# A change to a kernel

A Trainium2 kernel in raw Bass. Each change is traced through the code before it is run; then its result is given, and at the end why.

## The inputs

From the reference program:

~~~python
D_MODEL = 1024
BATCH = 1
SEQ = 512
DEPTH = 1
MIX_WIDTH = D_MODEL
DA_HEADS = 4
DA_QK_DIM = 64
DA_V_DIM = 2 * DA_QK_DIM
DA_WIDTH = DA_HEADS * DA_V_DIM
RET_HEADS = 4
RET_QK_DIM = 64
RET_V_DIM = 2 * RET_QK_DIM
RET_WIDTH = RET_HEADS * RET_V_DIM
Q_BLOCK = 128
RET_CHUNK = 128
EPS = 1e-6
DA_Q_COLS = DA_HEADS * 2 * DA_QK_DIM
DA_K_COLS = DA_HEADS * 2 * DA_QK_DIM
DA_V_COLS = DA_WIDTH
DA_G_COLS = DA_WIDTH
RET_Q_COLS = RET_HEADS * RET_QK_DIM
RET_K_COLS = RET_HEADS * RET_QK_DIM
RET_V_COLS = RET_WIDTH
RET_G_COLS = RET_WIDTH
IN_WIDTH = DA_Q_COLS + DA_K_COLS + DA_V_COLS + DA_G_COLS + RET_Q_COLS + RET_K_COLS + RET_V_COLS + RET_G_COLS
DEPTH_2 = 2
N_MIXERS = 2
N_MLSTM_LAYERS = (DEPTH_2 + N_MIXERS - 1) // N_MIXERS
N_ATTN_LAYERS = DEPTH_2 // N_MIXERS
MLSTM_HEADS = 4
MLSTM_QK_DIM = D_MODEL // (2 * MLSTM_HEADS)
MLSTM_V_DIM = D_MODEL // MLSTM_HEADS
MLSTM_CHUNK = 128
MLSTM_N_GATES = 4 * MLSTM_HEADS
FGATE_BIAS_LO = 3.0
FGATE_BIAS_HI = 6.0
def setup_inputs(seed=0):
    out = dict(first_inputs(seed))
    for name, value in second_inputs(seed + 1).items():
        if name != "x":
            out[name + "_2"] = value
    return out
def setup_inputs(seed=0):
    import zlib
    import numpy as np
    out = dict(_drawn_inputs(seed))
    spreads = {}
    factors = {'q_norm_w': 5.575,
     'k_norm_w': 6.895,
     'lambda_q1': 27.403,
     'lambda_k2': 3.135,
     'subln_w': 5.984,
     'norm_ffn_w_2': 3.168,
     'norm_final_w_2': 8.049,
     'mlstm_norm_w_2': 5.407,
     'attn_sink_2': 64.0,
     'attn_w_in_2': 3.0,
     'attn_w_out_2': 2.986}
    for name, (base, spread) in spreads.items():
        noise = np.random.default_rng([zlib.crc32(name.encode()), seed]).standard_normal(out[name].shape)
        drawn = base * np.exp(spread * noise) if base else spread * noise
        out[name] = __import__('jax').numpy.asarray(drawn.astype(out[name].dtype))
    for name, factor in factors.items():
        out[name] = (out[name] * factor).astype(out[name].dtype)
    return out
~~~

## The kernel

This version passes the check below. Parts that the changes do not touch are left out, as marked.

~~~python
import concourse.bass as bass
from concourse import mybir
ALU = mybir.AluOpType
ACT = mybir.ActivationFunctionType
F32 = mybir.dt.float32
F32R = mybir.dt.float32r
I32 = mybir.dt.int32
AX_X = mybir.AxisListType.X
S = 512
D = 1024
KT = 8
EPS = 1e-6
# ... lines 13 to 125 left out
        self.e, self.sems, self.met = e, sems, {}
    def wait_ge(self, name, value):
        if value > self.met.get(name, 0):
            self.met[name] = value
            self.e.wait_ge(self.sems[name], value)
class Tile:
    def __init__(self, kind, i, j, u, bank, base, after):
        self.kind, self.i, self.j, self.u, self.bank, self.base, self.after = kind, i, j, u, bank, base, after
# ... lines 134 to 136 left out
        self.slot, self.before, self.held, self.ring, self.seven = {}, {}, {}, 0, {}
# ... lines 138 to 162 left out
    def tile(self, kind, i, j, u, bank, base):
        t = Tile(kind, i, j, u, bank, base, self.bank.get(bank, ()))
        self.freed[FREED[kind]] = n = self.freed.get(FREED[kind], 0) + 1
        t.freed = (FREED[kind], n)
        self.bank[bank] = (t.freed,)
        self.tiles.append(t)
        return len(self.tiles) - 1
# ... lines 170 to 508 left out
def blocks_kernel(nc, A, out):
# ... lines 510 to 533 left out
    FT = sb("FT", [128, NFT, S])
# ... lines 535 to 545 left out
    sems = Sems()
# ... lines 547 to 602 left out
    def a_at(n):
        if n // 2 % 4 in (1, 2):
            return slice(0, 384)
        return slice(256 * (n % 2), 256 * (n % 2) + 256)
# ... lines 607 to 623 left out
    def seven_b(q, k):
        if q in (1, 4, 6):
            d, c = {1: (k, slice(0, 256)), 4: (4 + k, slice(0, 256)), 6: (4 + k, slice(256, 512))}[q]
# ... lines 627 to 633 left out
    def w_block(j, q):
# ... lines 635 to 637 left out
        r = slice(512 * q, min(512 * q + 512, n))
# ... lines 639 to 642 left out
    def c128(i):
        return slice(128 * i, 128 * i + 128)
# ... lines 645 to 656 left out
    def tensor_program(e):
# ... lines 658 to 672 left out
        def turn(b, src):
# ... lines 674 to 676 left out
        def spread(b, rc):
            return turn(b, lambda i: rc[:, i:i + 1].to_broadcast([128, 128]))
# ... lines 679 to 703 left out
        def fm(t, s):
            T = tiles[t]
            c = slice(128 * T.u, 128 * T.u + 128)
# ... lines 707 to 724 left out
        def tm(t, s):
# ... lines 726 to 728 left out
            w = slice(0, 256)
# ... lines 730 to 734 left out
        def mixed(t, k):
            T = tiles[t]
            c = slice(128 * T.u, 128 * T.u + 128)
# ... lines 738 to 761 left out
        def seven(j, q, bank, after, base):
# ... lines 763 to 769 left out
            for k in range(4):
# ... lines 771 to 774 left out
                o, c = region(bank, q), slice(128 * k, 128 * k + 128)
# ... lines 776 to 778 left out
        def dn(t, a, s):
            T = tiles[t]
            l, half, d = T.i
            c = slice(128 * T.u, 128 * T.u + 128)
# ... lines 783 to 807 left out
        def qk3(x):
            p.wait_ge("q2n", x + 1)
            free_misc(("qk3", x))
            turn(7, lambda i: FT[:, x % 2, c128(i)]).then_inc(sems["mpe"], 1)
        def hs(g):
            p.wait_ge("hv", g + 1)
            free_misc(("hs", g))
            turn(7, lambda i: FT[:, 10 + g % 2, c128(i)]).then_inc(sems["mpe"], 1)
        def sc(n):
# ... lines 817 to 820 left out
            for m in range(2):
                r = slice(64 * m, 64 * m + 64)
                t = mm3(PS[:, d_bank(n) + m, :], (FR[r, q, c128(qt)], FR[r, q + 1, c128(qt)]), (FR[r, k, :], FR[r, k + 1, :]), True, True)
                t.then_inc(sems["sc"], 1)
        def tn(n):
# ... lines 826 to 828 left out
            turn(4, lambda i: FT[:, 4 + n % 3, c128(i)]).then_inc(sems["tn"], 1)
# ... lines 830 to 836 left out
        def rs(n):
# ... lines 838 to 841 left out
            rows = [slice(64 * m, 64 * m + 64) for m in range(2)]
# ... lines 843 to 887 left out
        def a1(n):
# ... lines 889 to 893 left out
            kk = slice(k0 * 128, k1 * 128)
            rows = [slice(64 * m, 64 * m + 64) for m in range(2)]
# ... lines 896 to 922 left out
        def last():
            j = len(chunks) - 2
            def tile(th, u, ks):
                c, b = slice(256 * th, 256 * th + 256), 4 + 2 * th + u
                for f in ks:
                    a, k = divmod(f, 6)
                    h, lo = hid_slot(f)
                    cc = slice(u * 128, u * 128 + 128)
                    p.wait_ge("wl", wl(j + a, k))
                    t = mm3(PS[:, b, 0:256], (w_of(WHB, j + a, k, cc), w_of(WLB, j + a, k, cc)), (FR[:, h, c], FR[:, lo, c]),
                            f == 0, f == FH - 1)
                if f == FH - 1:
                    t.then_inc(sems["last"], 1)
# ... lines 936 to 975 left out
    def scalar_program(e):
# ... lines 977 to 1014 left out
        def prologue():
            e.dma_start(SM[:, 0:8], A["small"][:, 0:8]).then_inc(sems["n1"], 16)
            for n in range(2):
                cut = slice(256 * GROUPS[n][0], 256 * GROUPS[n][1])
# ... lines 1019 to 1022 left out
            for n, (a, b) in enumerate(GROUPS):
                cut = slice(256 * a, 256 * b)
# ... lines 1025 to 1157 left out
        def pa(hd, kt):
            n = 4 * hd + kt
            p.wait_ge("acol", 1)
            for d in range(2):
                p.wait_ge(f"nm{d}", 16 * (hd + 1))
                rest = slice(128 * kt + 128, 512) if d == 0 else slice(0, 128 * kt)
# ... lines 1164 to 1192 left out
        def bs(l, i):
            p.wait_ge("su", plain_end[l])
            p.wait_ge("xn", 8 * l + (i + 1 if i < 4 else 8))
            d, c = (slice(i, i + 1) if i < 4 else slice(4, 8)), slice(256, 512) if i == 5 else slice(0, 256)
# ... lines 1197 to 1234 left out
        def last():
# ... lines 1236 to 1240 left out
            for n, (th, u) in enumerate(((0, 0), (0, 1), (1, 0), (1, 1))):
                c = slice(256 * th, 256 * th + 256)
# ... lines 1243 to 1252 left out
    def vector_program(e):
# ... lines 1254 to 1293 left out
        def prologue():
# ... lines 1295 to 1298 left out
            for n, (a, b) in enumerate(GROUPS):
                cut = slice(256 * a, 256 * b)
# ... lines 1301 to 1411 left out
        def bs(l, i):
            p.wait_ge("bsh", 6 * l + i + 1)
            d, c = (slice(i, i + 1) if i < 4 else slice(4, 8)), slice(256, 512) if i == 5 else slice(0, 256)
# ... lines 1415 to 1561 left out
        def gt(n):
            F = lambda i: FT[:, i, :]
            B, Aa, M, NM, m = F(1), F(2), F(3), F(4), F(5)
            ones = [ONE[r, 0:1].to_broadcast([32, S]) for r in (slice(64, 96), slice(96, 128))]
# ... lines 1566 to 1612 left out
                p.wait_ge(f"nm{d}", 16 * (hd + 1))
                a = acol[:, kt * 64 + 32 * d + hd:kt * 64 + 32 * d + hd + 1]
                p.wait_ge("pg", 2 * (n - 2) + d + 1)
                tri = CO[:, K_TF:K_TF + 128] if d == 0 else CO[:, K_TB:K_TB + 128]
                stt(FT[:, 2 * (n % 2) + d, c128(kt)], FT[:, 8 + d, c128(kt)], a, tri, ALU.add, ALU.add).then_inc(sems["pt"], 1)
        def pb(hd, kt):
            n = 4 * hd + kt
            p.wait_ge("ap", n + 1)
            p.wait_ge("op", 8 * (hd - 1))
            for d in range(2):
                p.wait_ge("pex", 2 * n + d + 1)
                w = slice(128 * kt, 512) if d == 0 else slice(0, 128 * kt + 128)
                stt(FP[:, gt_slot(hd, kt + d), w], FT[:, 2 * (n % 2) + d, w], rcol[1][:, kt:kt + 1], PS[:, 2 + n % 2, w],
                    ALU.mult, ALU.mult).then_inc(sems["pg"], 1)
        def op(hd, i):
            n = 4 * hd + i
            q = n % 4
            p.wait_ge("op", 2 * n + 2)
            for d in range(2):
                ts(o_ng[q][:, d:d + 1], PS[:, 4 + d, 256:257], -1.0, ALU.mult)
            link(ts(o_dn[q][:, 0:1], PS[:, 4, 256:257], 0.0, ALU.add))
            linked()
            for d in range(2):
                em = ecol[:, i * 64 + 32 * d + hd:i * 64 + 32 * d + hd + 1]
                link(ts(o_dn[q][:, d:d + 1], PS[:, 4 + d, 256:257], o_ng[q][:, d:d + 1], ALU.max, em, ALU.max))
            linked()
            link(e.reciprocal(o_rn[q], o_dn[q]))
            linked()
            x = FT[:, 4 + q, 0:256]
            p.wait_ge("tm", n - 3)
            link(ts(x, PS[:, 4, 0:256], o_rn[q][:, 0:1], ALU.mult))
            linked()
            stt(x, PS[:, 5, 0:256], o_rn[q][:, 1:2], x, ALU.mult, ALU.add).then_inc(sems["opev"], 1)
        def on(hd, i):
            n = 4 * hd + i
            p.wait_ge("osq", n + 1)
            ts(o_me[n % 4], o_ss[n % 4], 1.0 / 256, ALU.mult, EPS, ALU.add).then_inc(sems["ome"], 1)
        def om(hd, i):
            n = 4 * hd + i
            p.wait_ge("onp", n + 1)
            x = FT[:, 4 + n % 4, 0:256]
            ts(x, x, o_pw[n % 4], ALU.mult).then_inc(sems["om"], 1)
        def mt(hd, i):
            n = 4 * hd + i
            p.wait_ge("tm", n + 1)
            p.wait_ge("gsc", 2 * hd + 2)
            o = G[:, 2 * hd:2 * hd + 2, c128(i)]
            tt(o, PS[:, 6, 0:256].rearrange("p (u n) -> p u n", u=2), o, ALU.mult).then_inc(sems["mtev"], 1)
        def tab(n):
            F = lambda i: FT[:, 8 + i, :]
            c1, c2 = 6.28125, 0.0019350051879882812
            c3 = 6.283185307179586 - c1 - c2
            p.wait_ge("tabd", n if n < 9 else 8)
            if n == 0:
                p.wait_ge("pos", 16)
                e.tensor_copy(F(0), F(3).bitcast(I32)).then_inc(sems["tabd"], 1)
            elif n == 1:
                ts(F(0), F(0), CO[:, K_FREQ:K_FREQ + 1], ALU.mult).then_inc(sems["tabd"], 1)
            elif n == 2:
                ts(F(1), F(0), 0.15915494309189535, ALU.mult, MAGIC, ALU.add).then_inc(sems["tabd"], 1)
            elif n == 3:
                ts(F(1), F(1), -MAGIC, ALU.add).then_inc(sems["tabd"], 1)
            elif n in (4, 5, 6):
                stt(F(0), F(1), -(c1, c2, c3)[n - 4], F(0), ALU.mult, ALU.add).then_inc(sems["tabd"], 1)
            elif n == 7:
                ts(F(0), F(0), 3.1415925, ALU.min, -3.1415925, ALU.max).then_inc(sems["tabd"], 1)
            elif n == 11:
                p.wait_ge("taba", 1)
                link(ts(FT[:, 1, :], FT[:, 1, :], CO[:, K_SGN:K_SGN + 1], ALU.mult))
            elif n == 12:
                p.wait_ge("taba", 2)
                link(tt(F(1), F(2), F(2), ALU.mult))
            elif n == 13:
                linked()
                link(ts(FT[:, 0, :], F(1), -2.0, ALU.mult, 1.0, ALU.add))
        def rq(x):
            f, g = FT[:, 2 + x % 2, :], FT[:, 4 + x % 2, :]
            if x == 0:
                rb(3)
                linked()
# ... lines 1693 to 1699 stand in the diff
            tt(f, f, g, ALU.add).then_inc(sems["ropd"], 1)
        def rr(x):
            p.wait_ge("rh", x + 1)
            split_low(FT[:, 2 + x % 2, :], a_slot(x)).then_inc(sems["ropr"], 1)
        def a1(n):
            pr, qb, g = n // 8, n // 2 % 4, n % 2
            w = 128 * (min(qb + 2, 4) - max(qb - 1, 0))
            mo = K_BAND + (128 if qb == 0 else 0)
            if n == 0:
                p.wait_ge("sm", 16)
                link(ts(nsk, SM[:, C_SINK:C_SINK + 16], -1.0, ALU.mult))
                linked()
            p.wait_ge("at", 2 * n - 4)
            for u in range(2):
                hq = (2 * (pr // 2) + u) * 4 + (pr % 2) * 2 + g
                p.wait_ge("sc", 48 + 2 * (n + 1 if a_at(n).stop == 256 else n) + u + 1)
                e.tensor_tensor_reduce(
                    out=FT[:, 6 + 2 * (n % 3) + u, 0:w], in0=PS[:, 2 + u, a_at(n)], in1=CO[:, mo:mo + w], scale=1.0,
                    scalar=nsk[:, hq:hq + 1], op0=ALU.add, op1=ALU.min, accum_out=a_nm[n % 4][:, u:u + 1]).then_inc(sems["scev"], 1)
        def a2(n):
            qb = n // 2 % 4
            w = 128 * (min(qb + 2, 4) - max(qb - 1, 0))
            q = n % 4
            p.wait_ge("a2", 2 * n + 2)
            link(e.reciprocal(a_rd[q], a_sm[q]))
            linked()
            for u in range(2):
                x = FT[:, 6 + 2 * (n % 3) + u, 0:w]
                i = ts(x, x, a_rd[q][:, u:u + 1], ALU.mult)
            i.then_inc(sems["a2n"], 1)
        def last():
            half = [slice(0, 256), slice(256, 512)]
            def add(th, u):
                n = 2 * th + u
                x = XT[:, 6 + u, half[th]]
                p.wait_ge("last", (1, 2, 3, 4)[n])
                tt(x, x, PS[:, 4 + n, 0:256], ALU.add).then_inc(sems["finx"], 1)
            def scale(th):
                p.wait_ge("c1", th + 1)
                ts(f_m[th], PS[:, 2 * th, 0:2], 1.0 / D, ALU.mult, EPS, ALU.add).then_inc(sems["finc"], 1)
            def store(th, *cuts):
                p.wait_ge("c2", th + 1)
                for lo, hi in cuts:
                    p.wait_ge("fin6", 6)
                    if hi > 6:
                        p.wait_ge("finm", 2 * th + hi - 6)
                    y = G[:, lo:hi, half[th]]
                    r = PS[:, 2 * th, 128:384].unsqueeze(1).to_broadcast([128, hi - lo, 256])
                    tt(y, y, r, ALU.mult).then_inc(sems["fout"], 1)
            add(0, 0)
            add(0, 1)
            scale(0)
            add(1, 0)
            store(0, (0, 4))
            add(1, 1)
            store(0, (4, 6), (6, 8))
            scale(1)
            store(1, (0, 1), (1, 3), (3, 5), (5, 7), (7, 8))
        steps = {"ts": tsum, "vs": sums, "s2": s2, "s3": s3, "s5": s5, "s6": s6, "fmul": fmul, "xn": xn, "bs": bs, "th": th,
                 "v": w_parts, "ev": ev, "fl": fl, "nc": norm_col, "nb": norm_bcast, "small": small, "qk2": qk2, "qk2b": qk2b,
                 "qk4": qk4, "sc": sc, "wt": wt, "hc": hc, "hv": hv, "hs": hs, "rs": rs, "dc": dc,
                 "mix": mix, "gs": gs, "gt": gt, "pa": pa, "pb": pb, "op": op, "on": on, "om": om, "mt": mt, "tab": tab,
                 "rq": rq, "rr": rr, "a1": a1, "a2": a2, "last": last}
        prologue()
        for u in units:
            if u[0] in steps:
                steps[u[0]](*u[1:])
    def gpsimd_program(e):
        p = Prog(e, sems)
        def rpow(o, i, n):
            return e.tensor_tensor(o, i, MH[:, 0:n], ALU.pow)
        def norm_col(n):
            p.wait_ge("mdv", P.used["nc", n] + 1)
            rpow(rcol[n], mcol[n], 4).then_inc(sems["rc"], 1)
        def qk2(x):
            p.wait_ge("q2e", x + 1)
            rpow(q_p[x % 2], q_m[x % 2], 8).then_inc(sems["q2p"], 1)
        def hc(g):
            p.wait_ge("hme", g + 1)
            rpow(h_p[g], h_m[g], 4).then_inc(sems["hp"], 1)
# ... lines 1780 to 1783 left out
            p.wait_ge("vs", 2 * m - 1)
            e.dma_start(s1, c[:, 1536:2048], accum_op=ALU.add).then_inc(sems["s1d"], 16)
            p.wait_ge("ng", m + 1)
            e.dma_start(s3, c[:, 1024:1536], accum_op=ALU.add).then_inc(sems["s3d"], 16)
        def on(hd, i):
            n = 4 * hd + i
            p.wait_ge("ome", n + 1)
            rpow(o_pw[n % 4], o_me[n % 4], 1).then_inc(sems["onp"], 1)
        def a1(n):
            pr, qb, g = n // 8, n // 2 % 4, n % 2
            w = 128 * (min(qb + 2, 4) - max(qb - 1, 0))
            p.wait_ge("ropd", 1)
            p.wait_ge("at", 2 * n - 4)
            p.wait_ge("scev", 48 + 1)
            for u in range(2):
                hq = (2 * (pr // 2) + u) * 4 + (pr % 2) * 2 + g
                e.tensor_copy(FT[:, 6 + 2 * (n % 3) + u, w:w + 1], nsk[:, hq:hq + 1]).then_inc(sems["snk"], 1)
        def last():
            for th in range(2):
                p.wait_ge("finc", th + 1)
                rpow(f_rc[th], f_m[th], 2).then_inc(sems["fino"], 1)
        e.memset(MH[:, :], -0.5).then_inc(sems["mh"], 1)
        p.wait_ge("mh", 1)
        steps = {"ws": ws, "nc": norm_col, "qk2": qk2, "hc": hc, "on": on, "a1": a1, "last": last}
        for u in units:
            if u[0] in steps:
                steps[u[0]](*u[1:])
    def sync_program(e):
        p = Prog(e, sems)
        def load_weights(j):
            ap, nk, wdt = chunks[j]
            if j not in P.seven:
                p.wait_ge("wl", P.read(j - 2))
                if j - 2 in P.seven:
                    p.wait_ge("vs", 2 * P.seven[j - 2] + 2)
                    p.wait_ge("ng", P.seven[j - 2] + 1)
                e.dma_start(RAW[:, j % 2, 0:nk * wdt], ap).then_inc(sems[f"wd{j % 2}"], 16)
                return
            m = P.seven.get(j - 2)
            for name, i, b in (("wb2", 2, 3), ("wd", 0, 2), ("wb3", 3, 4)):
                if m is not None:
                    p.wait_ge("wl", P.split[j - 2, {"wb2": 0, "wd": 4, "wb3": 5}[name]])
                    p.wait_ge("vs", 2 * m + 1 if i == 2 else 2 * m + 2 if i == 0 else 0)
                    p.wait_ge("ng", m + 1 if i == 0 else 0)
                elif i < P.parts(j - 2):
                    p.wait_ge("wl", P.split[j - 2, min(b, P.parts(j - 2)) - 1])
                c = slice(512 * i, 512 * b)
                e.dma_start(RAW[:, j % 2, c], ap[:, c]).then_inc(sems[f"{name}{j % 2}"], 16)
        def prologue():
            for n, (a, b) in enumerate(GROUPS):
                cut = slice(256 * a, 256 * b)
                e.dma_start(XT[:, a:b, :], xv[:, a:b, :]).then_inc(sems[f"x{n}"], 16)
                if n >= 2:
                    e.dma_start(RAW[:, 0, cut], chunks[0][0][:, cut]).then_inc(sems[f"u{n}"], 16)
                e.dma_start(RAW[:, 1, cut], chunks[1][0][:, cut]).then_inc(sems[f"v{n}"], 16)
            e.dma_start(SM[:, 8:NSMALL], A["small"][:, 8:NSMALL]).then_inc(sems["sm"], 16)
            e.dma_start(CO[:, :], A["const"]).then_inc(sems["co"], 16)
        def w_parts(j, q):
            nxt = j + 1
            if q == 0 and nxt < len(chunks):
                load_weights(nxt)
        def strips():
            e.dma_start(STR[:, :], A["dist"][:, 0:896]).then_inc(sems["st0"], 16)
            e.dma_start(DIST[:, 0:1152], A["dist"]).then_inc(sems["st1"], 16)
        def gt(n):
            if n == 8:
                p.wait_ge("gtn", 1)
                e.dma_start(ROWS, FT[0:64, 4, :]).then_inc(sems["rows"], 16)
        def rows(hd):
            p.wait_ge("rows", 16)
            p.wait_ge("pex", 8 * hd)
            p.wait_ge("acol", 1)
            for d in range(2):
                r = 32 * d + hd
                e.dma_start(FT[:, 8 + d, :], ROWS[r:r + 1, :].to_broadcast([128, S])).then_inc(sems[f"nm{d}"], 16)
        def pos():
            e.dma_start(FT[:, 11, :].bitcast(I32), A["pos"]).then_inc(sems["pos"], 16)
        def ev(t):
            T = tiles[t]
            if T.kind == "rope":
# ... lines 1864 to 1872 stand in the diff
            for n, (th, lo, hi) in enumerate(cuts):
                c = slice(256 * th, 256 * th + 256)
                p.wait_ge("fout", n + 1)
                e.dma_start(oo[:, lo:hi, c], G[:, lo:hi, c]).then_inc(sems["out"], 16)
            p.wait_ge("out", 16 * 8)
        steps = {"w": w_parts, "strips": strips, "gt": gt, "rows": rows, "pos": pos, "ev": ev, "last": last}
        prologue()
        load_weights(2)
        for u in units:
            if u[0] in steps:
                steps[u[0]](*u[1:])
    with nc.Block() as block:
        @block.sync
        def _(e):
            sync_program(e)
        @block.scalar
        def _(e):
            scalar_program(e)
        @block.vector
        def _(e):
            vector_program(e)
        @block.gpsimd
        def _(e):
            gpsimd_program(e)
        @block.tensor
        def _(e):
            tensor_program(e)
def lay_out(inputs):
    import numpy as np
    f = np.float32
    a = {k: np.asarray(v) for k, v in inputs.items()}
    def pack(w, blocks):
        w = w.reshape(w.shape[0] // 128, 128, w.shape[1] // 128, 128)[:, :, blocks, :]
        k, p, n, c = w.shape
        w = w.reshape(k, p, n // 2, 2, c).transpose(2, 1, 0, 3, 4)
        return np.ascontiguousarray(w).reshape(n // 2, p, k * 256)
    b1 = [12, 13, 14, 15, 24, 25, 26, 27, 8, 9, 10, 11, 0, 4, 1, 5, 2, 6, 3, 7, 16, 17, 18, 19, 20, 21, 22, 23]
    m = a["mlstm_w_in_2"][0]
    bm = []
    for h in range(4):
        bm += [16 + 2 * h, 17 + 2 * h, 8 + 2 * h, 9 + 2 * h, h, 4 + h]
    mg = np.zeros((1024, 128), f)
    bg = np.zeros((128,), f)
    for to, of in ((0, 0), (64, 4), (32, 8), (96, 12)):
        mg[:, to:to + 4] = m[:, 3072 + of:3072 + of + 4]
        bg[to:to + 4] = a["mlstm_b_gate_2"][0][of:of + 4]
    mg = np.ascontiguousarray(mg.reshape(8, 128, 128).transpose(1, 0, 2)).reshape(1, 128, 1024)
    aw = a["attn_w_in_2"][0]
    order = []
    for mm_ in range(2):
        for g in range(4):
            order += [(2 * mm_) * 4 + g, (2 * mm_ + 1) * 4 + g]
    qcols = np.concatenate([np.arange(h * 64, h * 64 + 64) for h in order])
    aw = aw[:, np.concatenate([np.arange(1024, 1536), qcols])]
    fi = a["ffn_w_in_2"]
    def pairs(l):
        w = pack(fi[l], fblocks)
        v = w.reshape(22, 128, 2, 4, 2, 128).transpose(0, 1, 4, 2, 3, 5).reshape(22, 128, 2048)
        return np.concatenate([w[:PLAIN], v[PLAIN:]])
    fo = a["ffn_w_out_2"]
    fblocks = [x for j in range(22) for x in (j, 22 + j)]
    oa, ob = [], []
    for l in range(2):
        for half in range(2):
            w = fo[l][half * 1408:(half + 1) * 1408]
            oa.append(pack(w[:768], list(range(8))))
            ob.append(pack(w[768:], list(range(8))))
    def col(w):
        return w.reshape(-1, 128).T
    def rep(w):
        return np.broadcast_to(w.reshape(1, -1), (128, w.size))
    small = np.concatenate([
        col(a["norm_w"][0]), col(a["norm_mix_w_2"][0]), col(a["norm_mix_w_2"][1]), col(a["norm_ffn_w_2"][0]),
        col(a["norm_ffn_w_2"][1]), col(a["norm_final_w_2"]), col(a["mlstm_norm_w_2"][0]),
        np.tile(a["q_norm_w"][0], 2)[:, None], np.tile(a["k_norm_w"][0], 2)[:, None], a["subln_w"][0][:, None],
        bg[:, None], rep(a["lambda_q1"][0]), rep(a["lambda_k1"][0]), rep(a["lambda_q2"][0]), rep(a["lambda_k2"][0]),
        rep(a["ret_decay_fwd"][0]), rep(a["ret_decay_bwd"][0]), rep(a["attn_sink_2"][0])], axis=1)
    assert small.shape == (128, NSMALL)
    p = np.arange(128)[:, None]
    q = np.arange(128)[None, :]
    ident = np.eye(128, dtype=f)
    tf = np.where(q >= p, 0.0, NEG)
    tb = np.where(q <= p, 0.0, NEG)
    band = np.concatenate([np.where(q >= p, 0.0, -NEG), np.zeros((128, 128)), np.where(q <= p, 0.0, -NEG)], axis=1)
    swap = np.arange(128) ^ 32
    perm = ident[swap]
    gs = np.stack([(np.arange(128) < 64), (np.arange(128) >= 64)], axis=1).astype(f)
    inv = (f(10000.0) ** (-(np.arange(32, dtype=f) / f(32)))).astype(f)
    freq = np.tile(inv, 4)[:, None]
    sgn = np.where((np.arange(128) % 64) < 32, -1.0, 1.0)[:, None]
    const = np.concatenate([ident, tf, tb, band, perm, gs, freq, sgn], axis=1).astype(f)
    assert const.shape == (128, NCONST)
    d = np.arange(896)[None, :] - p - 384
    mid = d[:, 384:512]
    dist = np.concatenate([np.abs(d), np.maximum(mid, 0), np.maximum(-mid, 0)], axis=1).astype(f)
    aout = a["attn_w_out_2"][0][qcols]
    return {
        "xT": np.ascontiguousarray(a["x"][0].T),
        "small": np.ascontiguousarray(small),
        "const": const,
        "dist": dist,
        "pos": np.ascontiguousarray(np.broadcast_to(a["positions_2"][0][None, :], (128, 512))),
        "w_in": pack(a["w_in"][0], b1),
        "w_out": pack(a["w_out"][0], list(range(8))),
        "m_gate": mg,
        "m_in": pack(m[:, :3072], bm),
        "m_out": pack(a["mlstm_w_out_2"][0], list(range(8))),
        "f_in": np.concatenate([pairs(l) for l in range(2)]),
        "f_oa": np.concatenate(oa),
        "f_ob": np.concatenate(ob),
        "a_in": pack(aw, [0, 4, 2, 3, 5, 1, 6, 7, 8, 9, 10, 11]),
        "a_out": pack(aout, list(range(8))),
    }
def kernel(**inputs):
    import numpy as _np
    import concourse.bacc as _bacc
    from concourse import mybir as _mybir
    from concourse.bass_utils import run_bass_kernel_spmd as _run
    nc = _bacc.Bacc("TRN2", target_bir_lowering=False, num_devices=1, dynamic_dma_scratch_size=1024)
    arrays = lay_out(inputs)
    aps = {}
    for name, a in arrays.items():
        aps[name] = nc.dram_tensor("in_" + name, a.shape, _mybir.dt.from_np(a.dtype), kind="ExternalInput").ap()
    out = nc.dram_tensor("out_0", (D, S), _mybir.dt.float32, kind="ExternalOutput").ap()
    blocks_kernel(nc, aps, out)
    r = _run(nc, [{"in_" + k: v for k, v in arrays.items()}], core_ids=[0])
    return _np.ascontiguousarray(r.results[0]["out_0"].T)[None]
~~~

## The check

Each version is built for the chip and then run in the instruction-level simulator with its race detector on. The run must end, and the outputs must be finite and agree with the reference within bounds. A version can fail by a data race, a semaphore race, a deadlock, NaN or inf, wrong values, a read of memory that it has not written, or a refusal by the build. The simulator fills memory that was never written with NaN and refuses most reads of bytes that still belong to an earlier tile.

## Change 1, to the kernel above

~~~diff
--- before.py
+++ after.py
@@ -1693,7 +1693,7 @@
                 link(tt(FT[:, 0, :], FT[:, 0, :], RB[:, :], ALU.mult))
                 link(tt(FT[:, 1, :], FT[:, 1, :], RB[:, :], ALU.mult))
                 linked()
-            p.wait_ge(f"h{x % 2}", 64 * (x // 2 + 1))
+            p.wait_ge(f"h{x % 2}", 32 * (x // 2 + 1))
             link(tt(g, g, FT[:, 1, :], ALU.mult))
             link(tt(f, f, FT[:, 0, :], ALU.mult))
             linked()
@@ -1864,9 +1864,9 @@
                 f, g = 2 + T.i % 2, 4 + T.i % 2
                 p.wait_ge("rope1", T.i + 1)
                 p.wait_ge("ropd", T.i - 1)
-                for r in range(0, 128, 32):
-                    o, i = slice(r, r + 32), slice(r ^ 32, (r ^ 32) + 32)
-                    e.dma_start(FT[o, g, :], FT[i, f, :]).then_inc(sems[f"h{T.i % 2}"], 16)
+                for b in range(2):
+                    o, i = (FT[:, x, :].rearrange("(a b c) n -> b a c n", a=2, b=2)[y] for x, y in ((g, b), (f, 1 - b)))
+                    e.dma_start(o, i).then_inc(sems[f"h{T.i % 2}"], 16)
         def last():
             oo = out.rearrange("(k p) s -> p k s", p=128)
             cuts = ((0, 0, 4), (0, 4, 6), (0, 6, 8), (1, 0, 1), (1, 1, 3), (1, 3, 5), (1, 5, 7), (1, 7, 8))
~~~

### Trace

1. Hunk one, in vector `rq(x)`, lowers the wait on `h{x % 2}` from `64 * (x // 2 + 1)` to `32 * (x // 2 + 1)`. Hunk two, in sync `ev(t)`, replaces four SBUF-to-SBUF DMAs of 32 partitions (slot f = 2 + T.i % 2 into slot g = 4 + T.i % 2 of `FT`) with two DMAs. Their operands are rearranged views, and each increments `h{T.i % 2}` by 16.

2. Does the semaphore total still match? Each rope tile formerly gave 4 × 16 = 64 and now gives 2 × 16 = 32. For x = 0 the wait is h0 >= 32, for x = 1 h1 >= 32, for x = 2 h0 >= 64, and for x = 7, were it reached, h1 >= 128. Each is the full sum up to that tile on its parity, so both transfers must land.

3. Can a later tile's increments fill an earlier wait? Tile x + 2 uses the same parity, and its DMAs follow `p.wait_ge("ropd", T.i - 1)`. For T.i = 2 that is ropd >= 1, which `tt(f, f, g, ALU.add).then_inc(sems["ropd"], 1)` gives in rq(0), after rq(0) has passed its h0 wait. For T.i = 3 it is ropd >= 2, after rq(1). No mixing of increments, and the same wait protects g from overwriting while it is read.

4. Is the intended mapping right? `"(a b c) n -> b a c n"` with a = 2, b = 2 gives c = 32 and partition = 64a + 32b + c. For b = 0, the destination is partitions 0-31 and 64-95, and the source, index 1, is 32-63 and 96-127. For b = 1 these are reversed. That is r ^ 32 for r = 0, 32, 64, 96, so as a logical permutation the two views equal the old four copies. The generator takes (g, b) first, then (f, 1 - b), so `o` and `i` are not exchanged.

5. Is each view a legal SBUF operand for a DMA? Selecting b leaves shape [2, 32, 512]. Its steps are 64 rows for a, one row for c, and one element for n. Dim 0 is therefore a, and the later dim c steps whole partitions. The Trainium skill's DMA Bandwidth and Descriptors page names this form, an SBUF tensor split over its partitions so that a non-leading dim steps partitions. It builds and runs, but the DGE takes the partition from dim 0 only and applies later steps inside that partition's row. The exemption there is a destination walked through a DGE shape register; these are plain `e.dma_start(o, i)` calls.

6. Where do the addresses go? `FT` is `[128, NFT, S]` fp32, and `FT[:, 11, :]` shows NFT >= 12. One slot is 2,048 bytes, so a row is at least 24,576 bytes. For the first tile and b = 0, if T.i is 0, the destination uses dim-0 partitions 0 and 64 and the source partitions 32 and 96. At c = 0 the destination offset is 4 × 2,048 = 8,192 within FT's row, which is valid. At c = 1 it is at least 32,768, past the end when NFT = 12. At c = 31 it is at least 770,048, against an active partition of 229,376 bytes. At c = 9 the source start is at least 225,280 and the destination start 229,376, already outside the partition even with FT at base 0. A larger NFT crosses sooner.

7. Could the extra rows be merged away? The 64-row gap between the two a blocks keeps a and c from becoming one uniform partition dim. A single dim-0 step cannot express 0-31 followed by 64-95. The old slices `slice(r, r + 32)` had partition in dim 0 alone.

8. The `rope1` wait still precedes the source read, and no wait was removed from sync. The two DMAs write disjoint logical partitions, so their missing mutual order is harmless if the view is honoured. Any other uses of the h names in left-out lines cannot be judged.

9. Semaphores and permutation close; the partition-split operand does not. By step 6 it leaves FT and then the partition on the first rope tile, before any value comparison, so an out-of-bounds or stale read outranks wrong values. The remaining doubt is a simulator that follows the view's flat indexing, in which case the copy would be exact. The forecast is an access outside the tensor at the first rope copy.

Verdict before the run: it reads memory that it has not written, or goes out of bounds (chance of passing: 38 in 100).

### Result

The version was refused by the build.

~~~text
AssertionError: Cannot rearrange SBTensorHandle or PSumTensorHandle across different partitions
  line 1887, in _: sync_program(e)
  line 1883, in sync_program: steps[u[0]](*u[1:])
  line 1868, in ev: o, i = (FT[:, x, :].rearrange("(a b c) n -> b a c n", a=2, b=2)[y] for x, y in ((g, b), (f, 1 - b)))
  line 1868, in <genexpr>: o, i = (FT[:, x, :].rearrange("(a b c) n -> b a c n", a=2, b=2)[y] for x, y in ((g, b), (f, 1 - b)))
~~~

## Trying a fix

Step 5 found the operand but had it build: `FT[:, x, :].rearrange("(a b c) n -> b a c n", a=2, b=2)` splits SBUF partitions, and the assertion at line 1868 in `ev` refuses it. A repair can use plain partition slices. Two DMAs can move two 32-partition blocks; vector copies supply the other two.

~~~diff
--- before.py
+++ after.py
@@ -1695,4 +1695,7 @@
                 linked()
             p.wait_ge(f"h{x % 2}", 32 * (x // 2 + 1))
+            for r in (32, 96):
+                link(e.tensor_copy(FT[r:r + 32, 4 + x % 2, :], FT[r - 32:r, 2 + x % 2, :]))
+            linked()
             link(tt(g, g, FT[:, 1, :], ALU.mult))
             link(tt(f, f, FT[:, 0, :], ALU.mult))
@@ -1865,7 +1868,6 @@
                 p.wait_ge("rope1", T.i + 1)
                 p.wait_ge("ropd", T.i - 1)
-                for b in range(2):
-                    o, i = (FT[:, x, :].rearrange("(a b c) n -> b a c n", a=2, b=2)[y] for x, y in ((g, b), (f, 1 - b)))
-                    e.dma_start(o, i).then_inc(sems[f"h{T.i % 2}"], 16)
+                for r in (0, 64):
+                    e.dma_start(FT[r:r + 32, g, :], FT[r + 32:r + 64, f, :]).then_inc(sems[f"h{T.i % 2}"], 16)
         def last():
             oo = out.rearrange("(k p) s -> p k s", p=128)
~~~

The DMAs fill partitions 0-31 and 64-95 of `g`, the vector copies fill 32-63 and 96-127, so all four blocks of the swap are present and each tile still adds 32 to its `h` semaphore. The copies follow the `h` wait and finish at `linked()` before either multiply changes `f` or `g`. The risk is a left-out wait that still expects 64, or a left-out definition of `link` that does not take these copies. Chance of passing: 82 in 100.

The patched version passed the check.

The run confirms that plain partition slices build, and that two DMAs of 32 partitions with two vector copies give the swap; the patched version was not run on a chip. It cures the fault. Given up: DMA moves half of each tile, the rest is vector work that waits for `h`, so those copies cannot overlap the DMAs. That `link` takes such copies rested on left-out lines, as the forecast said.

## Why change 1 failed

The rule is the builder's own: an `SBTensorHandle` or `PSumTensorHandle`, as the message puts it, may not be rearranged across different partitions. It acts while `sync_program(e)` traces its first rope tile, inside the generator, before `e.dma_start(o, i)` is reached. The wait change in `rq` plays no part. Before the change, `slice(r, r + 32)` indexed the partition axis without splitting it, so the rule had nothing to refuse.

On a chip. The build refuses this version, so no program exists and nothing reaches a chip.

The trace in hindsight. Step 5 went wrong. It saw that "Dim 0 is therefore a, and the later dim c steps whole partitions", but then took from the Trainium skill's DMA page that such a view "builds and runs", and assumed that the builder would make it. The code showed a `.rearrange` over the partition axis of `FT`, which is where a builder check could act. The one other printed rearrange of an on-chip operand, `PS[:, 6, 0:256].rearrange("p (u n) -> p u n", u=2)`, leaves `p` whole; `out.rearrange("(k p) s -> p k s", p=128)` splits its leading axis on a DRAM tensor. That was a hint, not the rule itself. Step 6's addresses therefore never arise. Step 9 allowed only a bad access or an exact copy and omitted refusal. Steps 2 to 4 hold, and the patched version keeps the sums of step 2 and the mapping of step 4.

To carry over. When a change to a raw Bass kernel rearranges an SBUF or PSUM tensor, check whether the pattern goes across partitions: there this builder refuses such a rearrange, as it did this one, which both splits and reorders the partition axis, whereas a plain slice such as `FT[r:r + 32, g, :]` stays within dim 0.
